# A change to a kernel

A Trainium2 kernel in Tile for eight cores. Each change is traced through the code before it is run; then its result is given, and at the end why.

## The inputs

From the reference program:

~~~python
D_MODEL = 2048
BATCH = 1
SEQ = 256
DEPTH = 1
GRID_W = 64
CTX_LEN = 256
DA_HEADS = 8
DA_HEAD_DIM = 64
DA_V = 2 * DA_HEAD_DIM
MLA_HEADS = 8
MLA_Q_RANK = 512
MLA_KV_RANK = 256
MLA_NOPE = 128
MLA_ROPE = 64
MLA_V = 128
MLA_SCALE = (MLA_NOPE + MLA_ROPE) ** -0.5
ROPE_DIM = 64
ROPE_THETA = 10000.0
FFN_HIDDEN = -(-8 * D_MODEL // (3 * 256)) * 256
Q_BLOCK = 128
EPS = 1e-6
DA_Q_W = DA_HEADS * 2 * DA_HEAD_DIM
DA_K_W = DA_HEADS * 2 * DA_HEAD_DIM
DA_V_W = DA_HEADS * DA_V
_IN_SIZES = (DA_Q_W, DA_K_W, DA_V_W, MLA_Q_RANK, MLA_KV_RANK, MLA_ROPE, D_MODEL, D_MODEL)
_IN_SPLITS = tuple(sum(_IN_SIZES[:i + 1]) for i in range(len(_IN_SIZES) - 1))
IN_W = sum(_IN_SIZES)
kernel_name = "hybrid_diffattn_mla_gated_dit_block"
_drawn_inputs = setup_float32
def setup_float32(seed: int = 0) -> dict:
    key = jax.random.key(0)
    ks = jax.random.split(key, 22)
    f32 = jnp.float32
    def w(k, shape, fan_in):
        return jax.random.normal(k, shape, f32) * fan_in ** -0.5
    def gain(k, shape):
        return 1.0 + 0.02 * jax.random.normal(k, shape, f32)
    return {
        "x": jax.random.normal(ks[0], (BATCH, SEQ, D_MODEL), f32),
        "c": jax.random.normal(ks[1], (BATCH, D_MODEL), f32),
        "ctx": jax.random.normal(ks[2], (BATCH, CTX_LEN, D_MODEL), f32),
        "c_ctx": jax.random.normal(ks[3], (D_MODEL,), f32),
        "w_ada": w(ks[4], (DEPTH, D_MODEL, 6 * D_MODEL), D_MODEL),
        "b_ada": 0.01 * jax.random.normal(ks[5], (DEPTH, 6 * D_MODEL), f32),
        "norm1_g": gain(ks[6], (DEPTH, D_MODEL)),
        "norm2_g": gain(ks[7], (DEPTH, D_MODEL)),
        "w_in": w(ks[8], (DEPTH, D_MODEL, IN_W), D_MODEL),
        "da_lambda": 0.1 * jax.random.normal(ks[9], (DEPTH, 4, DA_HEAD_DIM), f32),
        "da_subln_g": gain(ks[10], (DEPTH, DA_V)),
        "mla_q_norm_g": gain(ks[11], (DEPTH, MLA_Q_RANK)),
        "mla_kv_norm_g": gain(ks[12], (DEPTH, MLA_KV_RANK)),
        "w_uq": w(ks[13], (DEPTH, MLA_Q_RANK, MLA_HEADS * (MLA_NOPE + MLA_ROPE)), MLA_Q_RANK),
        "w_ukv": w(ks[14], (DEPTH, MLA_KV_RANK, MLA_HEADS * (MLA_NOPE + MLA_V)), MLA_KV_RANK),
        "w_o_da": w(ks[15], (DEPTH, DA_HEADS * DA_V, D_MODEL), DA_HEADS * DA_V),
        "w_o_mla": w(ks[16], (DEPTH, MLA_HEADS * MLA_V, D_MODEL), MLA_HEADS * MLA_V),
        "w_out": w(ks[17], (DEPTH, D_MODEL, D_MODEL), D_MODEL),
        "w_ffn_gate": w(ks[18], (DEPTH, D_MODEL, FFN_HIDDEN), D_MODEL),
        "w_ffn_up": w(ks[19], (DEPTH, D_MODEL, FFN_HIDDEN), D_MODEL),
        "w_ffn_down": w(ks[20], (DEPTH, FFN_HIDDEN, D_MODEL), FFN_HIDDEN),
        "final_norm_g": gain(ks[21], (D_MODEL,)),
    }
def setup_float32(seed=0):
    import zlib
    import numpy as np
    out = dict(_drawn_inputs(seed))
    spreads = {}
    factors = {'b_ada': 3.789,
     'norm1_g': 8.0,
     'norm2_g': 3.873,
     'da_lambda': 8.0,
     'da_subln_g': 24.118,
     'mla_q_norm_g': 8.0,
     'mla_kv_norm_g': 8.0,
     'final_norm_g': 7.496}
    for name, (base, spread) in spreads.items():
        noise = np.random.default_rng([zlib.crc32(name.encode()), seed]).standard_normal(out[name].shape)
        drawn = base * np.exp(spread * noise) if base else spread * noise
        out[name] = __import__('jax').numpy.asarray(drawn.astype(out[name].dtype))
    for name, factor in factors.items():
        out[name] = (out[name] * factor).astype(out[name].dtype)
    return out
def setup_inputs():
    return {k: jnp.asarray(v).astype(jnp.bfloat16) for k, v in setup_float32(0).items()}
~~~

## The kernel

This version passes the check below.

~~~python
import contextlib
import numpy as np
import concourse.bass as bass
from concourse import mybir
BF = mybir.dt.bfloat16
F16 = mybir.dt.float16
F32 = mybir.dt.float32
AF = mybir.ActivationFunctionType
ALU = mybir.AluOpType
AX = mybir.AxisListType
EPS = 1e-6
MLA_SCALE = (128 + 64) ** -0.5
DA_SCALE = 64 ** -0.5
CORES = ("core_a", "core_b", "hbm")
GROUPS = [list(range(8))]
def input_shard_spec():
    return {
        "x": (None, None, CORES),
        "ctx": (None, None, CORES),
        "w_uq": (None, None, CORES),
        "w_ukv": (None, None, CORES),
        "w_o_da": (None, None, CORES),
        "w_o_mla": (None, None, CORES),
        "w_out": (None, None, CORES),
        "w_ffn_gate": (None, None, CORES),
        "w_ffn_up": (None, None, CORES),
        "w_ffn_down": (None, CORES, None),
        "norm1_g": (None, CORES),
        "norm2_g": (None, CORES),
        "final_norm_g": (CORES,),
    }
def _tables():
    t = np.arange(256)
    inv = 10000.0 ** (-np.arange(16, dtype=np.float32) / 16)
    row = (t // 64).astype(np.float32)
    col = (t % 64).astype(np.float32)
    cos = np.zeros((128, 256), np.float32)
    sin = np.zeros((128, 256), np.float32)
    rot = np.zeros((128, 128), np.float32)
    for i in range(128):
        d = i % 64
        pos = row if d < 32 else col
        f = d % 16
        cos[i] = np.cos(pos * inv[f])
        sin[i] = np.sin(pos * inv[f])
        if d % 32 < 16:
            rot[i + 16, i] = -1.0
        else:
            rot[i - 16, i] = 1.0
    return cos, sin, rot
def kernel(tc, ins, outs):
    nc = tc.nc
    out = outs[0]
    V, S, G, T = nc.vector, nc.scalar, nc.gpsimd, nc.tensor
    SP = nc.sync
    cos_np, sin_np, rot_np = _tables()
    cst = np.concatenate([np.eye(128, dtype=np.float32), cos_np, sin_np, rot_np], axis=1)
    cst = np.ascontiguousarray(cst).astype(np.float16)
    d_id = nc.inline_tensor(np.ascontiguousarray(cst[:, 0:128]), name="c_id")
    d_cst = nc.inline_tensor(np.ascontiguousarray(cst[:, 128:]), name="c_cst")
    SYNC = mybir.DependencyInfo(mybir.DependencyClass.Sync, mybir.DependencyReason.DATA)
    chain = []
    def gated(inst, gate):
        if gate is not None:
            tc.add_manual_dep(inst.ins, gate.ins.name, SYNC, reason="an exchange goes first")
        return inst
    def bulk(inst, gate=None):
        gated(inst, gate)
        if len(chain) >= 3:
            tc.add_manual_dep(inst.ins, chain[-3].ins.name, SYNC, reason="keep the DMA queues short for the exchanges")
        chain.append(inst)
        return inst
    with contextlib.ExitStack() as es:
        P = es.enter_context(tc.sbuf_pool(name="P", bufs=1))
        W2 = es.enter_context(tc.sbuf_pool(name="W2", bufs=2))
        PS = es.enter_context(tc.psum_pool(name="PS", bufs=8))
        Ep = es.enter_context(tc.sbuf_pool(name="E", bufs=1))
        ET = mybir.EngineType
        es.enter_context(tc.manual_schedule(engines={ET.SP, ET.PE, ET.Activation, ET.DVE, ET.Pool}))
        def ps(shape, dt=F32):
            return PS.tile(shape, dt, tag="ps", name="ps")
        class Exchange:
            def __init__(self, dsts):
                self.dsts, self.i, self.incs = dsts, 0, []
                self.cc = es.enter_context(contextlib.ExitStack())
                self.h = self.cc.enter_context(tc.collective(replica_groups=GROUPS, shared_outs=dsts, sems=len(dsts)))
            def send(self, src, **pat):
                n_ = len(self.incs)
                pat = pat or dict(repeat="R p f -> S p R f")
                self.incs.append(self.h.remote_dma_broadcast_einops(self.dsts[n_], src, remote_sem=self.h.sems[n_], **pat))
            def wait(self, n=None):
                end = len(self.incs) if n is None else self.i + n
                while self.i < end:
                    self.h.wait_inc(self.h.sems[self.i], self.incs[self.i], acquire=[self.dsts[self.i]])
                    self.i += 1
            def close(self):
                self.wait()
                self.cc.close()
        pid_sp = SP.partition_id()
        xo = P.tile([128, 4, 256], BF, name="xo")
        for i, n_ in ((2, "x"), (0, "ctx")):
            S.dma_start(out=xo[:, i:i + 2, :], in_=ins[n_][0].rearrange("(t p) c -> p t c", p=128))
        id16 = P.tile([128, 128], F16, name="id16")
        S.dma_start(out=id16[:], in_=d_id[:, :])
        stgc = P.tile([32, 128], BF, name="stgc")
        G.dma_start(out=stgc[0:16, :], in_=ins["c"][0, :].rearrange("(k p) -> k p", p=128))
        G.dma_start(out=stgc[16:32, :], in_=ins["c_ctx"][:].rearrange("(k p) -> k p", p=128))
        stgb = P.tile([14, 128], BF, name="stgb")
        S.dma_start(out=stgb[12:14, :], in_=ins["norm1_g"][0, :].rearrange("(b p) -> b p", p=128))
        ssa = P.tile([128, 8, 4], F32, name="ssa")
        hT = Ep.tile([128, 2, 2, 8, 256], F16, name="hT", offset=86528)
        lata = Ep.tile([128, 2, 8, 256], F16, name="lata", offset=102912)
        omla = P.tile([128, 8, 256], BF, name="omla")
        odaa = P.tile([128, 8, 256], BF, name="odaa")
        ma = Ep.tile([128, 2, 8, 256], BF, name="ma", offset=57344)
        ua = P.tile([128, 2, 8, 257], BF, name="ua")
        sta2 = P.tile([128, 8, 2], F32, name="sta2")
        xa = Exchange([ssa[:]] + [hT[:, i // 2, i % 2] for i in range(4)] + [lata[:, 1], lata[:, 0], omla[:], odaa[:], ma[:, 0], ma[:, 1], ua[:, 0], ua[:, 1], sta2[:]])
        stg = P.tile([9, 128], BF, name="stg")
        mhalf = P.tile([128, 4], F32, name="mhalf")
        V.memset(mhalf[:], -0.5)
        onesb = P.tile([128, 1], BF, name="onesb")
        V.memset(onesb[:], 1.0)
        ones32 = P.tile([128, 128], F32, name="ones32")
        V.memset(ones32[:], 1.0)
        wd5 = Ep.tile([128, 2048], BF, name="wd5", offset=65536)
        V.memset(wd5[64:128, :], 0.0)
        hh = P.tile([128, 6, 256], BF, name="hh")
        V.memset(hh[64:128, 5, :], 0.0)
        for dst, src in (
            (stg[0:2, :], ins["norm2_g"][0, :].rearrange("(b p) -> b p", p=128)),
            (stg[2:3, :], ins["da_subln_g"][0:1, :]),
            (stg[3:7, :], ins["mla_q_norm_g"][0, :].rearrange("(s p) -> s p", p=128)),
            (stg[7:9, :], ins["mla_kv_norm_g"][0, :].rearrange("(s p) -> s p", p=128)),
        ):
            G.dma_start(out=dst, in_=src)
        w_ada, w_in = ins["w_ada"], ins["w_in"]
        def ada_load(j, off, gate=None, at=0):
            t = Ep.tile([128, 16, 256], BF, name=f"ada{j}", offset=off)
            for h in range(2):
                bulk(SP.dma_start(
                    out=t[:, 8 * h:8 * h + 8, :],
                    in_=w_ada[0, 1024 * h:1024 * h + 1024, bass.ds(pid_sp * 256 + j * 2048, 256)].rearrange("(k p) c -> p k c", p=128),
                ), gate if h == at else None)
            return t
        def win_load(name, c0, stride, n, off, gate=None, halves=None):
            t = Ep.tile([128, 16, n], BF, name=name, offset=off)
            halves = halves or (2 if n > 128 else 1)
            for h in range(halves):
                r = 2048 // halves
                bulk(SP.dma_start(
                    out=t[:, 16 // halves * h:16 // halves * (h + 1), :],
                    in_=w_in[0, r * h:r * (h + 1), bass.ds(pid_sp * stride + c0, n)].rearrange("(k p) c -> p k c", p=128),
                ), gate if h == 0 else None)
            return t
        ada = {}
        ada[1] = ada_load(1, 0)
        SP.dma_start(
            out=stgb[0:12, :],
            in_=ins["b_ada"][0, :].rearrange("(j c) -> j c", j=6)[:, bass.ds(pid_sp * 256, 256)].rearrange("j (b p) -> j b p", p=128),
        )
        def to_columns(rows, n, name):
            pv = ps([128, n], BF)
            T.transpose(pv[:], rows[:], ident[0:n, 0:n])
            v = P.tile([128, n], F32, name=name)
            V.tensor_copy(v[:], pv[:])
            return v
        ident = P.tile([128, 128], BF, name="ident")
        V.tensor_copy(ident[:], id16[:])
        ssx = P.tile([128, 4], F32, name="ssx")
        def own_stats(i):
            junk = W2.tile([128, 256], BF, name="junk")
            return V.scalar_tensor_tensor(junk[:], xo[:, i, :], 1.0, xo[:, i, :], op0=ALU.mult, op1=ALU.mult, accum_out=ssx[:, i:i + 1])
        def warm(n):
            p = ps([128, 256])
            for _ in range(n):
                T.matmul(p[:], ident[:], xo[:, 0, :], start=True, stop=True)
        for i in (2, 3, 0, 1):
            stats_done = own_stats(i)
        vecc = to_columns(stgc, 32, "vecc")
        cth = P.tile([128, 32], F32, name="cth")
        S.activation(cth[:], vecc[:], AF.Tanh, scale=0.5)
        xa.send(ssx[:])
        xa.wait()
        ada[0] = ada_load(0, 8192, stats_done)
        wlat = win_load("wlat", 3072, 128, 128, 40960)
        csil = P.tile([128, 16, 2], F16, name="csil")
        cs2 = P.tile([128, 32], F32, name="cs2")
        V.scalar_tensor_tensor(cs2[:], cth[:], 1.0, vecc[:], op0=ALU.add, op1=ALU.mult)
        V.tensor_scalar(csil[:].rearrange("p k s -> p s k"), cs2[:].rearrange("p (s k) -> p s k", s=2), 0.5, None, op0=ALU.mult)
        def ada_mv(j, n):
            pp = [ps([128, 2]) for _ in range(2)]
            for k in range(16):
                for b in range(2):
                    T.matmul(pp[b][:, 0:n], ada[j][:, k, b * 128:(b + 1) * 128], csil[:, k, 0:n], start=(k == 0), stop=(k == 15))
            return pp
        msx = P.tile([128, 4], F32, name="msx")
        V.tensor_reduce(msx[:], ssa[:].rearrange("p r t -> p t r"), axis=AX.X, op=ALU.add)
        V.tensor_scalar(msx[:], msx[:], 1.0 / 2048, EPS, op0=ALU.mult, op1=ALU.add)
        rsx = P.tile([128, 4], F32, name="rsx")
        G.tensor_tensor(rsx[:], msx[:], mhalf[:], op=ALU.pow)
        vecb = to_columns(stgb, 14, "vecb")
        bada, g1n = vecb[:, 0:12].rearrange("p (j b) -> p j b", j=6), vecb[:, 12:14]
        modm = P.tile([128, 2, 2, 2], F32, name="modm")
        bt = P.tile([128, 2], F32, name="bt")
        V.tensor_scalar(bt[:], bada[:, 1, :], 1.0, None, op0=ALU.add)
        pp = ada_mv(1, 2)
        dgx = P.tile([128, 4, 128], F16, name="dgx")
        for i in (2, 3, 0, 1):
            V.tensor_scalar(dgx[:, i, :], id16[:], rsx[:, i:i + 1], None, op0=ALU.mult)
        for b in range(2):
            V.tensor_scalar(modm[:, :, 0, b], pp[b][:, 0:2], bt[:, b:b + 1], g1n[:, b:b + 1], op0=ALU.add, op1=ALU.mult)
        pt = [ps([128, 512]) for _ in range(2)]
        for i in (2, 3, 0, 1):
            for b in range(2):
                T.matmul(pt[b][:, i * 128:(i + 1) * 128], xo[:, i, b * 128:(b + 1) * 128], dgx[:, i, :], start=True, stop=True)
        pp = ada_mv(0, 2)
        for b in range(2):
            V.tensor_scalar(modm[:, :, 1, b], pp[b][:, 0:2], bada[:, 0, b:b + 1], None, op0=ALU.add)
        hb = Ep.tile([128, 2, 2, 256], F16, name="hb", offset=113664)
        for st in range(2):
            src = [pt[b][:, (1 - st) * 256:(1 - st) * 256 + 256] for b in range(2)]
            V.tensor_scalar(hb[:, st, 0, :], src[0], modm[:, st, 0, 0:1], modm[:, st, 1, 0:1], op0=ALU.mult, op1=ALU.add)
            hb_done = S.activation(hb[:, st, 1, :], src[1], AF.Identity, bias=modm[:, st, 1, 1:2], scale=modm[:, st, 0, 1:2])
        for i in range(4):
            xa.send(hb[:, i // 2, i % 2, :])
        xa.wait()
        wk = win_load("wk", 1024, 128, 128, 45056, hb_done, 2)
        wuqr = Ep.tile([128, 4, 192], BF, name="wuqr", offset=125440)
        bulk(SP.dma_start(out=wuqr[:], in_=ins["w_uq"][0].rearrange("(s p) c -> p s c", p=128)))
        wukvr = Ep.tile([128, 2, 256], BF, name="wukvr", offset=127488)
        SP.dma_start(out=wukvr[:], in_=ins["w_ukv"][0].rearrange("(s p) c -> p s c", p=128))
        warm(18)
        vecg = to_columns(stg, 9, "vecg")
        g2n, gda, gql, gkl = vecg[:, 0:2], vecg[:, 2:3], vecg[:, 3:7], vecg[:, 7:9]
        gda8 = P.tile([128, 1], F32, name="gda8")
        V.tensor_scalar(gda8[:], gda, 0.8, None, op0=ALU.mult)
        def proj(w, c0, m, st):
            p = ps([128, 256])
            for b in range(2):
                for R in range(8):
                    T.matmul(p[0:m, :], w[:, 2 * R + b, c0:c0 + m], hT[:, st, b, R, :], start=(b == 0 and R == 0), stop=(b == 1 and R == 7))
            return p
        lat = Ep.tile([128, 2, 256], F16, name="lat", offset=117760)
        kT = Ep.tile([128, 512], F16, name="kT", offset=118784)
        qT = Ep.tile([128, 256], F16, name="qT", offset=122880)
        vda = Ep.tile([128, 4, 128], BF, name="vda", offset=119808)
        p = proj(wlat, 0, 128, 0)
        S.copy(lat[:, 1, :], p[:])
        p = proj(wlat, 0, 128, 1)
        lat_done = V.tensor_copy(lat[:, 0, :], p[:])
        xa.send(lat[:, 1, :])
        xa.send(lat[:, 0, :])
        xa.wait()
        cstt = P.tile([128, 640], F16, name="cstt")
        bulk(SP.dma_start(out=cstt[:], in_=d_cst[:, :]), lat_done)
        cosT, sinT, rot = cstt[:, 0:256], cstt[:, 256:512], cstt[:, 512:640]
        wuq = P.tile([128, 4, 192], F16, name="wuq")
        wukv = P.tile([128, 2, 256], F16, name="wukv")
        wv = win_load("wv", 2048, 128, 128, 49152)
        wga = win_load("wga", 3904, 256, 256, 69632)
        wq = win_load("wq", 0, 128, 128, 53248)
        lamr = P.tile([128, 4, 64], BF, name="lamr")
        SP.dma_start(out=lamr[:], in_=ins["da_lambda"][0:1, :, :].broadcast_to([128, 4, 64]))
        gfr = P.tile([128, 256], BF, name="gfr")
        SP.dma_start(out=gfr[:], in_=ins["final_norm_g"][:].rearrange("(o c) -> o c", o=1).broadcast_to([128, 256]))
        wgb = win_load("wgb", 3904 + 2048, 256, 256, 77824)
        womla = P.tile([128, 8, 256], BF, name="womla")
        bulk(SP.dma_start(out=womla[:], in_=ins["w_o_mla"][0, :, :].rearrange("(k p) c -> p k c", p=128)))
        woda = P.tile([128, 8, 256], BF, name="woda")
        bulk(SP.dma_start(out=woda[:], in_=ins["w_o_da"][0, :, :].rearrange("(k p) c -> p k c", p=128)))
        wout = P.tile([128, 16, 256], BF, name="wout")
        for h in range(2):
            bulk(SP.dma_start(out=wout[:, 8 * h:8 * h + 8, :], in_=ins["w_out"][0, 1024 * h:1024 * h + 1024, :].rearrange("(k p) c -> p k c", p=128)))
        ada[2] = ada_load(2, 0)
        ada[4] = ada_load(4, 8192)
        def rope_raw(psrc, m):
            raw = W2.tile([128, 256], F16, name="rraw", bufs=3)
            S.copy(raw[0:m, :], psrc)
            return raw
        def rope_rot(raw, m):
            pr = ps([128, 256])
            T.matmul(pr[0:m, :], rot[0:m, 0:m], raw[0:m, :], start=True, stop=True)
            return pr[0:m, :]
        def rope_mix(dst, pa, pr, m):
            t1 = W2.tile([128, 256], F32, name="rt1")
            t2 = W2.tile([128, 256], F32, name="rt2")
            V.tensor_tensor(t1[0:m, :], pa, cosT[0:m, :], op=ALU.mult)
            V.tensor_tensor(t2[0:m, :], pr, sinT[0:m, :], op=ALU.mult)
            V.tensor_tensor(dst, t1[0:m, :], t2[0:m, :], op=ALU.add)
        latx = lata[:, 1]
        for i in range(4):
            V.tensor_scalar(wuq[:, i, :], wuqr[:, i, :], gql[:, i:i + 1], None, op0=ALU.mult)
        pkx, pkc = ps([128, 256]), ps([128, 256])
        for h in range(2):
            for st, p in ((0, pkx), (1, pkc)):
                for k in range(8 * h, 8 * h + 8):
                    T.matmul(p[:], wk[:, k, :], hT[:, st, k % 2, k // 2, :], start=(k == 0), stop=(k == 15))
        rawk = rope_raw(pkx[:], 128)
        S.copy(kT[:, 0:256], pkc[:])
        for i in range(2):
            S.activation(wukv[:, i, :], wukvr[:, i, :], AF.Copy, scale=gkl[:, i:i + 1])
        skv = Ep.tile([128, 2, 2, 256], BF, name="sqkv", offset=113664)
        V.tensor_tensor(skv[:], lata[:, :, 4:6, :], lata[:, :, 4:6, :], op=ALU.mult)
        pqr = ps([64, 256])
        for i in range(4):
            T.matmul(pqr[:], wuq[:, i, 128:192], latx[:, i, :], start=(i == 0), stop=(i == 3))
        rawq = rope_raw(pqr[:], 64)
        pqn = ps([128, 256])
        for i in range(4):
            T.matmul(pqn[:], wuq[:, i, 0:128], latx[:, i, :], start=(i == 0), stop=(i == 3))
        qn = Ep.tile([128, 256], F16, name="qn", offset=123392)
        S.copy(qn[:], pqn[:])
        pst = ps([128, 4])
        for t in range(4):
            for i in range(2):
                T.matmul(pst[:, t:t + 1], skv[:, t // 2, i, (t % 2) * 128:(t % 2) * 128 + 128], onesb[:], start=(i == 0), stop=(i == 1))
        msl = P.tile([128, 6], F32, name="msl")
        rl = P.tile([128, 6], F32, name="rl")
        V.tensor_scalar(msl[:, 2:6], pst[:], 1.0 / 256, EPS, op0=ALU.mult, op1=ALU.add)
        G.tensor_tensor(rl[:, 2:6], msl[:, 2:6], mhalf[:, 0:4], op=ALU.pow)
        kr = Ep.tile([64, 512], F16, name="kr", offset=124416)
        V.tensor_copy(kr[:, 0:256], lata[0:64, 0, 6, :])
        prkr = rope_rot(latx[:, 6, :], 64)
        rope_mix(kr[:, 256:512], latx[0:64, 6, :], prkr, 64)
        vml = Ep.tile([128, 4, 128], BF, name="vml", offset=120832)
        kn = Ep.tile([128, 512], F16, name="kn", offset=121856)
        ktks = []
        for t in range(4):
            pkv = ps([128, 256])
            for i in range(2):
                T.matmul(pkv[:], lata[:, t // 2, 4 + i, (t % 2) * 128:(t % 2) * 128 + 128], wukv[:, i, :], start=(i == 0), stop=(i == 1))
            ktk = W2.tile([128, 128], F16, name="ktk", bufs=4)
            V.tensor_scalar(ktk[:], pkv[:, 0:128], rl[:, 2 + t:3 + t], None, op0=ALU.mult)
            S.activation(vml[:, t, :], pkv[:, 128:256], AF.Copy, scale=rl[:, 2 + t:3 + t])
            ktks.append(ktk)
        pr = rope_rot(rawq, 64)
        qr = Ep.tile([64, 256], F16, name="qr", offset=123904)
        rope_mix(qr[:], rawq[0:64, :], pr, 64)
        prk = rope_rot(rawk, 128)
        sq = Ep.tile([128, 4, 256], BF, name="sqq", offset=111104)
        S.activation(sq[:], latx[:, 0:4, :], AF.Square)
        def smax_exp(psc, scale):
            mx = W2.tile([128, 1], F32, name="mx", bufs=6)
            V.tensor_reduce(mx[:], psc[:], axis=AX.X, op=ALU.max)
            nb = W2.tile([128, 1], F32, name="nb", bufs=6)
            V.tensor_scalar(nb[:], mx[:], scale, -1.0, op0=ALU.mult, op1=ALU.mult)
            pe = W2.tile([128, 512], BF, name="pe", bufs=6)
            sm = W2.tile([128, 1], F32, name="sm", bufs=6)
            S.activation(pe[:], psc[:], AF.Exp, bias=nb[:], scale=scale, accum_out=sm[:])
            return pe, sm
        def smax_diag(sm, extra):
            r = W2.tile([128, 1], F32, name="rr", bufs=6)
            V.reciprocal(r[:], sm[:])
            dg = W2.tile([128, 128], BF, name="dg", bufs=6)
            if extra is None:
                V.tensor_scalar(dg[:], ident[:], r[:], None, op0=ALU.mult)
            else:
                V.tensor_scalar(dg[:], ident[:], r[:], extra[:], op0=ALU.mult, op1=ALU.mult)
            return dg
        def transpose_probs(parts, name, off):
            aT = Ep.tile([128, 4, 256], BF, name=name, offset=off)
            for h in range(2):
                pa = ps([128, 2, 256])
                for kk in range(2):
                    kt = 2 * h + kk
                    for t in range(2):
                        for i, (pe, dg) in enumerate(parts[t]):
                            T.matmul(pa[:, kk, t * 128:(t + 1) * 128], pe[:, kt * 128:(kt + 1) * 128], dg[:],
                                     start=(i == 0), stop=(i == len(parts[t]) - 1))
                if h == 0:
                    V.tensor_copy(aT[:, 0:2, :], pa[:])
                else:
                    S.copy(aT[:, 2:4, :], pa[:])
            return aT
        def vproj(i):
            p = ps([128, 128])
            st, t = (1, i) if i < 2 else (0, i - 2)
            for b in range(2):
                for R in range(8):
                    T.matmul(p[:], hT[:, st, b, R, t * 128:(t + 1) * 128], wv[:, 2 * R + b, :], start=(b == 0 and R == 0), stop=(b == 1 and R == 7))
            return p
        tg = P.tile([128, 4, 256], BF, name="tg")
        def gate(i, w, b):
            p = proj(w, b * 128, 128, 0)
            S.activation(tg[:, i, :], p[:], AF.Tanh, scale=0.5)
        def put_vda(i, p):
            S.copy(vda[:, i, :], p[:])
        put_vda(0, vproj(0))
        ptk = ps([128, 512], F16)
        for t in range(4):
            T.transpose(ptk[:, t * 128:(t + 1) * 128], ktks[t][:], id16[:])
        V.tensor_copy(kn[:], ptk[:])
        put_vda(1, vproj(1))
        pst = ps([128, 2])
        for t in range(2):
            for i in range(4):
                T.matmul(pst[:, t:t + 1], sq[:, i, t * 128:(t + 1) * 128], onesb[:], start=(i == 0), stop=(i == 3))
        V.tensor_scalar(msl[:, 0:2], pst[:], 1.0 / 512, EPS, op0=ALU.mult, op1=ALU.add)
        G.tensor_tensor(rl[:, 0:2], msl[:, 0:2], mhalf[:, 0:2], op=ALU.pow)
        rq = P.tile([128, 2], F32, name="rq")
        V.tensor_scalar(rq[:], rl[:, 0:2], MLA_SCALE, None, op0=ALU.mult)
        psm = []
        for t in range(2):
            psc = ps([128, 512])
            T.matmul(psc[:], qn[:, t * 128:(t + 1) * 128], kn[:], start=True, stop=False)
            T.matmul(psc[:], qr[:, t * 128:(t + 1) * 128], kr[:], start=False, stop=True)
            psm.append(psc)
        rope_mix(kT[:, 256:512], rawk[:], prk, 128)
        em = [smax_exp(psm[t], rq[:, t:t + 1]) for t in range(2)]
        dm = [smax_diag(em[t][1], None) for t in range(2)]
        put_vda(2, vproj(2))
        put_vda(3, vproj(3))
        pq = proj(wq, 0, 128, 0)
        raw = rope_raw(pq[:], 128)
        aT = transpose_probs([[(em[t][0], dm[t])] for t in range(2)], "aTm", 127488)
        pr = rope_rot(raw, 128)
        rope_mix(qT[:], raw[:], pr, 128)
        gate(0, wga, 0)
        po = ps([128, 256])
        for kt in range(4):
            T.matmul(po[:], vml[:, kt, :], aT[:, kt, :], start=(kt == 0), stop=(kt == 3))
        oml = P.tile([128, 256], BF, name="oml")
        V.tensor_copy(oml[:], po[:])
        xa.send(oml[:])
        def da_scores(t):
            r = []
            for s in range(2):
                psc = ps([128, 512])
                T.matmul(psc[:], qT[64 * s:64 * s + 64, t * 128:(t + 1) * 128], kT[64 * s:64 * s + 64, :], start=True, stop=True)
                r.append(psc)
            return r
        ed = [smax_exp(p, DA_SCALE) for t in range(2) for p in da_scores(t)]
        gate(1, wga, 1)
        lprod = P.tile([128, 2, 64], F32, name="lprod")
        lr = lamr[:].rearrange("p (a b) d -> p a b d", b=2)
        V.tensor_tensor(lprod[:], lr[:, :, 0, :], lr[:, :, 1, :], op=ALU.mult)
        lsum = P.tile([128, 2], F32, name="lsum")
        V.tensor_reduce(lsum[:], lprod[:], axis=AX.X, op=ALU.add)
        lexp = P.tile([128, 2], F32, name="lexp")
        S.activation(lexp[:], lsum[:], AF.Exp)
        nlam = P.tile([128, 1], F32, name="nlam")
        V.scalar_tensor_tensor(nlam[:], lexp[:, 1:2], -0.2, lexp[:, 0:1], op0=ALU.add, op1=ALU.subtract)
        dd = [smax_diag(ed[i][1], nlam if i % 2 else None) for i in range(4)]
        gate(2, wgb, 0)
        p3 = ps([128, 256])
        def gate3(b):
            for R in range(8):
                T.matmul(p3[:], wgb[:, 2 * R + b, 128:256], hT[:, 0, b, R, :], start=(b == 0 and R == 0), stop=(b == 1 and R == 7))
        gate3(0)
        aT = transpose_probs([[(ed[2 * t][0], dd[2 * t]), (ed[2 * t + 1][0], dd[2 * t + 1])] for t in range(2)], "aTd", 125440)
        gate3(1)
        S.activation(tg[:, 3, :], p3[:], AF.Tanh, scale=0.5)
        msd = P.tile([128, 2], F32, name="msd")
        pos = []
        for t in range(2):
            po = ps([128, 128])
            for kt in range(4):
                T.matmul(po[:], aT[:, kt, t * 128:(t + 1) * 128], vda[:, kt, :], start=(kt == 0), stop=(kt == 3))
            junk = W2.tile([128, 128], BF, name="junk2")
            S.activation(junk[:], po[:], AF.Square, accum_out=msd[:, t:t + 1])
            pos.append(po)
        V.tensor_scalar(msd[:], msd[:], 1.0 / 128, EPS, op0=ALU.mult, op1=ALU.add)
        rsd = P.tile([128, 2], F32, name="rsd")
        G.tensor_tensor(rsd[:], msd[:], mhalf[:, 0:2], op=ALU.pow)
        xa.wait()
        ons = []
        for t in range(2):
            on = W2.tile([128, 128], BF, name="on")
            V.tensor_scalar(on[:], pos[t][:], rsd[:, t:t + 1], None, op0=ALU.mult)
            ons.append(on)
        m2 = Ep.tile([128, 2, 256], F32, name="m2", offset=118784)
        def merge_b(b):
            pb = ps([128, 256])
            for k in range(8):
                T.matmul(pb[:], womla[:, k, b * 128:(b + 1) * 128], omla[:, k, :], start=(k == 0), stop=(k == 7))
            V.scalar_tensor_tensor(m2[:, b, :], tg[:, 2 + b, :], 1.0, pb[:], op0=ALU.add, op1=ALU.mult)
        merge_b(0)
        m1 = Ep.tile([128, 2, 256], F32, name="m1", offset=115712)
        pt = ps([128, 256], BF)
        for t in range(2):
            T.transpose(pt[:, t * 128:(t + 1) * 128], ons[t][:], ident[:])
        oda = P.tile([128, 256], BF, name="oda")
        oda_done = V.tensor_scalar(oda[:], pt[:], gda8[:], None, op0=ALU.mult)
        xa.send(oda[:])
        ada[3] = ada_load(3, 16384, oda_done, 1)
        merge_b(1)
        pt = ps([128, 2, 256], BF)
        for b in range(2):
            for t in range(2):
                T.transpose(pt[:, b, t * 128:(t + 1) * 128], xo[:, 2 + t, b * 128:(b + 1) * 128], ident[:])
        xoT = P.tile([128, 2, 256], BF, name="xoT")
        V.tensor_copy(xoT[:], pt[:])
        xa.wait()
        g1h = P.tile([128, 2], F32, name="g1h")
        A2 = P.tile([128, 2], F32, name="A2")
        u = P.tile([128, 2, 257], BF, name="u")
        pp = ada_mv(2, 1)
        for b in range(2):
            V.tensor_scalar(g1h[:, b:b + 1], pp[b][:, 0:1], bada[:, 2, b:b + 1], 0.5, op0=ALU.add, op1=ALU.mult)
        pp = ada_mv(4, 1)
        for b in range(2):
            V.tensor_scalar(A2[:, b:b + 1], pp[b][:, 0:1], bada[:, 4, b:b + 1], 1.0, op0=ALU.add, op1=ALU.add)
        V.tensor_tensor(A2[:], A2[:], g2n, op=ALU.mult)
        gA = P.tile([128, 2], F32, name="gA")
        V.tensor_tensor(gA[:], A2[:], g1h[:], op=ALU.mult)
        xoA = Ep.tile([128, 2, 256], F32, name="xoA", offset=121856)
        for b in range(2):
            V.tensor_scalar(xoA[:, b, :], xoT[:, b, :], A2[:, b:b + 1], None, op0=ALU.mult)
        wgu0 = Ep.tile([128, 16, 512], BF, name="wgu0", offset=28672)
        wgu1 = Ep.tile([128, 16, 896], BF, name="wgu1", offset=0)
        def ffn_load(tl, c0, n_, up, gate=None, hs=(0, 1)):
            w = ins["w_ffn_up"] if up else ins["w_ffn_gate"]
            for h in hs:
                bulk(SP.dma_start(
                    out=tl[:, 8 * h:8 * h + 8, up * n_:(up + 1) * n_],
                    in_=w[0, 1024 * h:1024 * h + 1024, c0:c0 + n_].rearrange("(k p) c -> p k c", p=128),
                ), gate if h == hs[0] else None)
        ffn_load(wgu0, 0, 256, 0, None, (0,))
        m = P.tile([128, 2, 256], BF, name="m")
        for b in range(2):
            pa = ps([128, 256])
            for k in range(8):
                T.matmul(pa[:], woda[:, k, b * 128:(b + 1) * 128], odaa[:, k, :], start=(k == 0), stop=(k == 7))
            V.scalar_tensor_tensor(m1[:, b, :], tg[:, b, :], 1.0, pa[:], op0=ALU.add, op1=ALU.mult)
            m_done = V.tensor_tensor(m[:, b, :], m1[:, b, :], m2[:, b, :], op=ALU.add)
            xa.send(m[:, b, :])
        xa.wait()
        ffn_load(wgu0, 0, 256, 0, m_done, (1,))
        ffn_load(wgu0, 0, 256, 1, None, (0,))
        pp = ada_mv(3, 1)
        for b in range(2):
            V.tensor_scalar(u[:, b, 256:257], pp[b][:, 0:1], bada[:, 3, b:b + 1], None, op0=ALU.add)
        x1 = Ep.tile([128, 2, 256], F32, name="x1", offset=123904)
        sx = Ep.tile([128, 2, 256], BF, name="sx", offset=125952)
        pws = [ps([128, 256]) for _ in range(2)]
        for b in range(2):
            for o in range(2):
                for R in range(8):
                    T.matmul(pws[o][:], wout[:, 2 * R + b, o * 128:(o + 1) * 128], ma[:, b, R, :], start=(b == 0 and R == 0), stop=(b == 1 and R == 7))
                if b == 1:
                    u_done = V.scalar_tensor_tensor(u[:, o, 0:256], pws[o][:], gA[:, o:o + 1], xoA[:, o, :], op0=ALU.mult, op1=ALU.add)
                    V.scalar_tensor_tensor(x1[:, o, :], pws[o][:], g1h[:, o:o + 1], xoT[:, o, :], op0=ALU.mult, op1=ALU.add)
                    xa.send(u[:, o, :])
                    S.activation(sx[:, o, :], x1[:, o, :], AF.Square)
        ffn_load(wgu0, 0, 256, 1, u_done, (1,))
        ffn_load(wgu1, 256, 448, 0)
        ffn_load(wgu1, 256, 448, 1)
        wd = Ep.tile([128, 5, 2048], BF, name="wd", offset=45056)
        for i in range(5):
            bulk(SP.dma_start(out=wd[:, i, :], in_=ins["w_ffn_down"][0, 128 * i:128 * i + 128, :]))
        bulk(SP.dma_start(out=wd5[0:64, :], in_=ins["w_ffn_down"][0, 640:704, :]))
        ada[5] = ada_load(5, 86528)
        def row_sums(sqt, name):
            pst = ps([128, 2])
            for t in range(2):
                for b in range(2):
                    T.matmul(pst[:, t:t + 1], sqt[:, b, t * 128:(t + 1) * 128], onesb[:], start=(b == 0), stop=(b == 1))
            dst = P.tile([128, 2], F32, name=name)
            V.tensor_copy(dst[:], pst[:])
            return dst
        def row_rstd(sta, name):
            sr = P.tile([128, 2], F32, name=name + "r")
            V.tensor_reduce(sr[:], sta[:].rearrange("p r t -> p t r"), axis=AX.X, op=ALU.add)
            V.tensor_scalar(sr[:], sr[:], 1.0 / 2048, EPS, op0=ALU.mult, op1=ALU.add)
            rr = P.tile([128, 2], F32, name=name + "rr")
            G.tensor_tensor(rr[:], sr[:], mhalf[:, 0:2], op=ALU.pow)
            return rr
        st2 = row_sums(sx, "st2")
        xa.send(st2[:])
        warm(16)
        xa.close()
        x1h = Ep.tile([128, 2, 256], BF, name="x1h", offset=121856)
        x1l = Ep.tile([128, 2, 256], BF, name="x1l", offset=122880)
        V.tensor_copy(x1h[:], x1[:])
        V.tensor_tensor(x1l[:], x1[:], x1h[:], op=ALU.subtract)
        wg5 = Ep.tile([128, 16, 128], BF, name="wg5", offset=111360)
        def ffn_half(p, i, up, b):
            for R in range(8):
                k = 2 * R + b
                if i < 2:
                    w = wgu0[:, k, up * 256 + i * 128:up * 256 + i * 128 + 128]
                elif i < 5:
                    c = up * 448 + (i - 2) * 128
                    w = wgu1[:, k, c:c + 128]
                else:
                    w = wg5[:, k, :]
                T.matmul(p[:], w, ua[:, b, R, :], start=(b == 0 and R == 0), stop=(b == 1 and R == 7))
        rb = Ep.tile([128, 256], F32, name="rb", offset=126976)
        def ffn_evac(i, pg, pu):
            bg = W2.tile([128, 2], F32, name="bg")
            zg = W2.tile([128, 256], F32, name="zg")
            sg = W2.tile([128, 256], F32, name="sg")
            zu = W2.tile([128, 256], F32, name="zu")
            V.tensor_copy(bg[:, 0:1], pg[:, 256:257])
            V.tensor_tensor(zg[:], pg[:, 0:256], rb[:], op=ALU.mult)
            if i < 5:
                S.activation(sg[:], zg[:], AF.Silu, bias=bg[:, 0:1])
                V.tensor_copy(bg[:, 1:2], pu[:, 256:257])
                V.tensor_tensor(zu[:], pu[:, 0:256], rb[:], op=ALU.mult)
                V.scalar_tensor_tensor(hh[:, i, :], zu[:], bg[:, 1:2], sg[:], op0=ALU.add, op1=ALU.mult)
            else:
                S.activation(sg[64:128, :], zg[0:64, :], AF.Silu, bias=bg[0:64, 0:1])
                V.scalar_tensor_tensor(hh[0:64, 5, :], zg[64:128, :], bg[64:128, 0:1], sg[64:128, :], op0=ALU.add, op1=ALU.mult)
        acc = {(i, up): ps([128, 257]) for i in range(2) for up in range(2)}
        for b in range(2):
            for i in range(2):
                ffn_half(acc[i, 0], i, 0, b)
        r2 = row_rstd(sta2, "n2")
        dgf = W2.tile([128, 2, 128], F32, name="dgf", bufs=1)
        for t in range(2):
            V.tensor_scalar(dgf[:, t, :], ident[:], r2[:, t:t + 1], None, op0=ALU.mult)
        for i in range(2):
            for b in range(2):
                ffn_half(acc[i, 1], i, 1, b)
        prb = ps([128, 256])
        for t in range(2):
            T.matmul(prb[:, t * 128:(t + 1) * 128], ones32[:], dgf[:, t, :], start=True, stop=True)
        V.tensor_copy(rb[:], prb[:])
        ffn_evac(0, acc[0, 0], acc[0, 1])
        ffn_evac(1, acc[1, 0], acc[1, 1])
        mids = [[ps([128, 257]) for _ in range(2)] for _ in range(3)]
        for up in range(2):
            for i in range(2, 5):
                for b in range(2):
                    ffn_half(mids[i - 2][up], i, up, b)
                if up == 1:
                    if i == 2:
                        V.tensor_copy(wg5[:, :, 0:64], wgu1[:, :, 384:448])
                        V.tensor_copy(wg5[:, :, 64:128], wgu1[:, :, 832:896])
                    ffn_evac(i, mids[i - 2][0], mids[i - 2][1])
        p = ps([128, 257])
        for b in range(2):
            ffn_half(p, 5, 0, b)
        ffn_evac(5, p, p)
        PIECES = ((0, 128), (128, 64), (192, 64))
        dra, ya, sta, ygs, osb, dps = [], [], [], [], [], []
        for i, (lo, n) in enumerate(PIECES):
            dra.append(Ep.tile([128, 8, 2 * n], BF, name=f"dra{i}", offset=94720 + 32 * lo))
            dps.append(Ep.tile([128, 8, 2 * n], BF, name=f"dp{i}", offset=69632 + 32 * lo))
            ya.append(Ep.tile([n, 8, 256], BF, name=f"ya{i}", offset=4096 * i))
            osb.append(Ep.tile([n, 2048], BF, name=f"osb{i}", offset=12288 + 4096 * i))
            ygs.append(P.tile([n, 256], BF, name=f"yg{i}"))
            sta.append(P.tile([n, 8, 2], F32, name=f"sta3{i}"))
        rstd = [None] * len(PIECES)
        xc = Exchange([dra[0][:], dra[1][:], sta[0][:], ya[0][:], sta[1][:], ya[1][:], dra[2][:], sta[2][:], ya[2][:]])
        g2v = P.tile([128, 2], F32, name="g2v")
        dg2 = P.tile([128, 2, 128], F16, name="dg2")
        def down(i, g0, g1):
            lo, n = PIECES[i]
            per = 512 // n
            ng = 16 // per
            dflat = dps[i][:].rearrange("p s f -> p (s f)")
            for g in range(g0, g1):
                if i == 0 and g == 0:
                    pds = [ps([128, 128]) for _ in range(4)]
                    for ks in (range(5), (5,)):
                        for o in range(4):
                            for k in ks:
                                w = wd[:, k, o * 128:(o + 1) * 128] if k < 5 else wd5[:, o * 128:(o + 1) * 128]
                                T.matmul(pds[o][:], w, hh[:, k, lo:lo + n], start=(k == 0), stop=(k == 5))
                    for o in range(4):
                        (V.tensor_copy if o % 2 == 0 else S.copy)(dflat[:, o * 128:(o + 1) * 128], pds[o][:])
                    continue
                halves = 2 if g == ng - 1 else 1
                pd = [ps([128, 512 // halves]) for _ in range(halves)]
                for q in range(per):
                    dst = pd[q * halves // per][:, (q % (per // halves)) * n:(q % (per // halves) + 1) * n]
                    o = g * per + q
                    for k in range(6):
                        w = wd[:, k, o * 128:(o + 1) * 128] if k < 5 else wd5[:, o * 128:(o + 1) * 128]
                        T.matmul(dst, w, hh[:, k, lo:lo + n], start=(k == 0), stop=(k == 5))
                if g < ng - 1:
                    (V.tensor_copy if g % 2 == 0 else S.copy)(dflat[:, g * 512:(g + 1) * 512], pd[0][:])
                else:
                    S.copy(dflat[:, g * 512:g * 512 + 256], pd[0][:])
                    V.tensor_copy(dflat[:, g * 512 + 256:(g + 1) * 512], pd[1][:])
            if g1 == ng:
                xc.send(dps[i][:], rearrange="R p S f -> S p R f")
        def total_res(i):
            lo, n = PIECES[i]
            pq = [ps([n, 128]) for _ in range(2)]
            for b in range(2):
                T.matmul(pq[b][:], x1h[:, b, lo:lo + n], ident[:], start=True, stop=False)
                T.matmul(pq[b][:], x1l[:, b, lo:lo + n], ident[:], start=False, stop=False)
            return pq
        def total(i, pq):
            lo, n = PIECES[i]
            st = P.tile([n, 2], F32, name=f"st3{i}")
            for b in range(2):
                for R in range(8):
                    T.matmul(pq[b][:], dra[i][:, R, b * n:(b + 1) * n], dg2[:, b, :], start=False, stop=(R == 7))
                junk = W2.tile([128, 256], BF, name="junk")
                S.activation(junk[0:n, 0:128], pq[b][:], AF.Square, accum_out=st[:, b:b + 1])
                yg_done = V.tensor_tensor(ygs[i][:, b * 128:(b + 1) * 128], pq[b][:], gfr[0:n, b * 128:(b + 1) * 128], op=ALU.mult)
            xc.send(st[:])
            xc.send(ygs[i][:])
            return yg_done
        def scale(i):
            n = PIECES[i][1]
            sr = P.tile([n, 1], F32, name=f"sr3{i}")
            V.tensor_reduce(sr[:], sta[i][:].rearrange("p r t -> p (r t)"), axis=AX.X, op=ALU.add)
            V.tensor_scalar(sr[:], sr[:], 1.0 / 2048, EPS, op0=ALU.mult, op1=ALU.add)
            rr = P.tile([n, 1], F32, name=f"rr3{i}")
            G.tensor_tensor(rr[:], sr[:], mhalf[0:n, 0:1], op=ALU.pow)
            rstd[i] = rr
        def store(i):
            lo, n = PIECES[i]
            yflat = ya[i][:].rearrange("p r c -> p (r c)")
            V.tensor_scalar(osb[i][:, 0:1600], yflat[:, 0:1600], rstd[i][:], None, op0=ALU.mult)
            S.activation(osb[i][:, 1600:2048], yflat[:, 1600:2048], AF.Copy, scale=rstd[i][:])
            return lambda gate: gated(SP.dma_start(out=out[0, lo:lo + n, :], in_=osb[i][:]), gate)
        down(0, 0, 4)
        pp = ada_mv(5, 1)
        for b in range(2):
            V.tensor_scalar(g2v[:, b:b + 1], pp[b][:, 0:1], bada[:, 5, b:b + 1], None, op0=ALU.add)
        for b in range(2):
            V.tensor_scalar(dg2[:, b, :], id16[:], g2v[:, b:b + 1], None, op0=ALU.mult)
        xc.wait()
        down(1, 0, 2)
        total(0, total_res(0))
        xc.wait(1)
        xc.wait(1)
        scale(0)
        xc.wait(1)
        down(2, 0, 1)
        total(1, total_res(1))
        down(2, 1, 2)
        store(0)(None)
        xc.wait(1)
        scale(1)
        xc.wait(1)
        pq = total_res(2)
        xc.wait(1)
        put = store(1)
        put(total(2, pq))
        xc.wait(1)
        scale(2)
        xc.close()
        store(2)(None)
~~~

## The check

Each version is built for the chip and then run in the instruction-level simulator with its race detector on. The run must end, and the outputs must be finite and agree with the reference within bounds. A version can fail by a data race, a semaphore race, a deadlock, NaN or inf, wrong values, a read of memory that it has not written, or a refusal by the build. The simulator fills memory that was never written with NaN and refuses most reads of bytes that still belong to an earlier tile. Tile gives a tile its slot at its first write; tiles of one tag take their slots in the order in which the code first writes them, while other ready work may be reordered; a deadlock over slots is found when the kernel is built. The race detector takes semaphore waits and drains, with what follows from them, as order. Queue order serves between TensorE's matmuls and transposes, except in the row-tile case below; on another engine it does not order a compute instruction's write after an earlier compute instruction's read, whatever the distance. It also counts as data races, when nothing orders them, two engines on one PSUM bank and 32-partition quadrant, reads included; two matmuls from different row tiles of one tiling mode into one bank and quadrant; and two Pool instructions in which different Q7 cores both read or both write the same 16 partitions, the cores being counted from each operand's start partition. A wait on an engine's compute instruction covers its earlier compute instructions. Most reads of SBUF or PSUM bytes last written under another tensor's name are refused, padding included.

## Change 1, to the kernel above

~~~diff
--- before.py
+++ after.py
@@ -566,10 +566,7 @@
             rr = P.tile([128, 2], F32, name=name + "rr")
             G.tensor_tensor(rr[:], sr[:], mhalf[:, 0:2], op=ALU.pow)
             return rr
-        st2 = row_sums(sx, "st2")
-        xa.send(st2[:])
-        warm(16)
-        xa.close()
+        warm(10)
         x1h = Ep.tile([128, 2, 256], BF, name="x1h", offset=121856)
         x1l = Ep.tile([128, 2, 256], BF, name="x1l", offset=122880)
         V.tensor_copy(x1h[:], x1[:])
@@ -606,6 +603,9 @@
         for b in range(2):
             for i in range(2):
                 ffn_half(acc[i, 0], i, 0, b)
+            if b == 0:
+                xa.send(row_sums(sx, "st2")[:])
+                xa.close()
         r2 = row_rstd(sta2, "n2")
         dgf = W2.tile([128, 2, 128], F32, name="dgf", bufs=1)
         for t in range(2):
~~~

### Trace

1. Hunks in order.
   - Hunk 1 removes `st2 = row_sums(sx, "st2")`, `xa.send(st2[:])`, `warm(16)` and `xa.close()` from before the `x1h`/`x1l` split. It puts `warm(10)` there. It touches two `ps` tiles, that of `row_sums` and that of `warm`, the last `xa` send, and every outstanding `xa` wait.
   - Hunk 2 adds `if b == 0: xa.send(row_sums(sx, "st2")[:])` and `xa.close()` inside the gate loop, after both `i` trips of b = 0. It touches `sx`, one `ps` tile, `sta2`, and the waits for `ua[:, 0]`, `ua[:, 1]` and `sta2`.

2. Send numbering. The destinations of `xa` are: 0 `ssa`, 1 to 4 `hT`, 5 and 6 `lata`, 7 `omla`, 8 `odaa`, 9 and 10 `ma`, 11 and 12 `ua`, 13 `sta2`. The `u` loop sends 11 and 12. The moved send is still the fourteenth, so it takes index 13, `sta2[:]`. Shapes agree: `st2` is [128, 2] and `sta2` is [128, 8, 2]. Numbering is unchanged.

3. Waits that go with the removed block. The last `xa.wait()` before the hunk follows the `m` sends. At that point `len(self.incs)` is 11, so the loop runs up to i = 10 and leaves `self.i` at 11. The `u` sends raise the length to 13 and no wait follows them. In the old text `xa.close()` ran i = 11, 12, 13, with `acquire=[self.dsts[self.i]]` naming `ua[:, 0]`, `ua[:, 1]` and `sta2` before any FFN matmul.

4. New order by hand. Trip b = 0, i = 0 calls `ffn_half(acc[0, 0], 0, 0, 0)`. For R = 0, 1, ..., 7 it issues `T.matmul(p[:], w, ua[:, b, R, :], ...)` and reads `ua[:, 0, 0, :]` through `ua[:, 0, 7, :]`. Trip i = 1 reads the same eight blocks. Only then does `xa.close()` perform `wait_inc(sems[11], ...)`. Trip b = 1 reads `ua[:, 1]` after the waits.
   Question: does anything order the b = 0 reads behind arrival of `ua[:, 0]`?

5. Candidate closers.
   - `warm(10)` reads only `ident` and `xo`. It takes time but waits for nothing from a peer.
   - The PE does depend on this core's `u` work through `x1` and `sx` in `row_sums`, which now stands after the b = 0 reads. That would cover only local work anyway.
   - The weights `wgu0` gate the matmuls on local loads; `bulk(...)` with `u_done` follows the local VectorE write of `u`. A peer's transfer is not part of it.
   - If the local send were itself counted as a writer of `ua`, it would still cover one core's share. Blocks R from the other seven cores land through their DMAs, and only semaphore 11 reports them. The Trainium skill's DMA page says that only the full completion count shows the data has landed.

   None of these orders the reads against the remote writes. Sixteen TensorE reads of `ua[:, 0]` are therefore unordered with remote DMA writes to the same SBUF bytes, on all eight cores.

6. What those bytes hold. `ua` comes from pool `P` with `bufs=1` and no instruction writes it locally. A read ahead of arrival meets NaN fill. With late arrival or early arrival the missing order is the same. How the builder treats a shared output read before its acquire is not visible in the printed lines.

7. Remaining places: PSUM. Four `acc` tiles are named, but two are first written in the b = 0 trips. The `pst` tile of `row_sums` is written next and is evacuated by `V.tensor_copy(dst[:], pst[:])`, then `acc[0, 1]` and `acc[1, 1]` follow. Four accumulators, `pst` and later `prb` make six, under `bufs=8`. No slot cycle arises, and b = 1 continues the open groups in their own banks.

8. Remaining places: memory overlays. `sx` occupies 125952 to 126976 and is now read later. `rb` starts at 126976 and `x1l` ends at 123904, so neither overwrites it. `wg5` at 111360 is written much later. These reads stay valid.

9. Deadlock question. Each core's send of `st2` depends on local matmuls and its own `sx` only, and `xa.close()` follows it. No core needs another's `sta2` to issue its own, so there is no cycle. `row_rstd(sta2, "n2")` still comes after the close.

10. Weighing. The unordered b = 0 reads of `ua[:, 0]` exist on every schedule. A never-written read is the alternative face of the same fault if the read beats every arrival. The forecast is a data race between TensorE reads and the peers' remote DMA writes.

Verdict before the run: it fails with a data race (chance of passing: 4 in 100).

### Result

The version failed with a data race.

~~~text
concourse.bass_interp.WorkerRaceCondition: Worker process crashed during simulation: 1 (exit code 1), 2 (exit code 1), 3 (exit code 1), 4 (exit code 1), 5 (exit code 1), 6 (exit code 1), 7 (exit code 1), 8 (exit code 1)
Worker 1 raised bass_rust.RaceCondition: Multi-core race on ua_126: prior op issued by core 0, current op issued by core 0 (detected on core 0)
READ(ua_126) without proper synchronization with prior op WRITE(ua_126) that updates collective_11_88 to 2, but this READ only waited on collective_11_88 >= 0.
Prior Instruction I-1082 :  PL RemoteDMABroadcastHostgenTriggerAnt wait:S[DVE_88]>=108 out=[dt.bfloat16@ua_126_set:[[4112, 128], [1, 2056]]] in=[dt.bfloat16@u_905_set:[[514, 128], [1, 257]]] contiguous_bytes=514 remote_sem=112 remote_sem_name=collective_11_88 local_sem_update=SyncUpdate(sync_type='semaphore', id=127, ant_name='DMAHOSTGEN0_88', update_mode='sem-add-imm', update_value=16, update_reg=None) src_stride_d=0 src_stride_i=262144 src_stride_j=0 dst_stride_s=514 dst_stride_i=262144 dst_stride_j=0 dim_i=128 dim_j=1 dst_shared=False cce=0 cce_dtype=0 replica_group_size=8 port_peer_only=Fa [cut]
Current Instruction I-1132 :  PE Matmult wait:S[DVE_88]>=97 out=[dt.float32@ps_1128_set:[[257, 128], [1, 257]]] in=[dt.bfloat16@ua_126_set:[[4112, 128], [1, 257]], dt.bfloat16@wgu0_984_set:[[8192, 128], [1, 128]]] start_tensor_calc=True stop_tensor_calc=False tile_size=(128, 128) tile_position=(0, 0) ldweights=False  layer=timed_kernel
Prior Instruction Traceback:
File "kernel.py", line 544, in kernel
xa.send(u[:, o, :])
File "kernel.py", line 90, in send
self.incs.append(self.h.remote_dma_broadcast_einops(self.dsts[n_], src, remote_sem=self.h.sems[n_], **pat))
Current Instruction Traceba
~~~

## Trying a fix

Steps 4 and 5 found this. Current I-1132, a PE Matmult, reads `ua[:, 0]` having waited only for `collective_11_88 >= 0`, while I-1082, the broadcast of `xa.send(u[:, o, :])`, raises it to 2. The wait for index 11 must precede the gate loop.

~~~diff
--- before.py
+++ after.py
@@ -568,4 +568,5 @@
             return rr
         warm(10)
+        xa.wait(1)
         x1h = Ep.tile([128, 2, 256], BF, name="x1h", offset=121856)
         x1l = Ep.tile([128, 2, 256], BF, name="x1l", offset=122880)
~~~

At this line `self.i` is 11, so `xa.wait(1)` declares exactly the count of `ua[:, 0]` before its sixteen reads per core. `xa.close()` then takes 12 and 13 before the b = 1 reads and `row_rstd`. No peer's `u` send needs `st2`, so no cycle arises. The moved `row_sums` takes one more PSUM slot between open groups, and `sx` keeps its bytes. A second fault hidden behind the first remains possible but seems unlikely. Chance of passing: 91 in 100.

The patched version passed the check.

The run confirms the forecast: the patched version passed, though it was not run on a chip. The patch cures the fault. The sixteen b = 0 gate matmuls over `ua[:, 0]`, the first of its 88 reads per core and not all of them, now wait for its count, while `ua[:, 1]` and `sta2` stay with the moved `xa.close()`. No line of the change is given up. The overlap lost of reading `ua[:, 0]` before its arrival was never valid. No other place needs mending.

## Why change 1 failed

The deciding rule is that of `acquire`: a declared wait holds this core's later accesses of the acquired buffer, and no access that the code writes before it. Each of eight senders adds 2, so the full count is 16. Before the change `xa.close()` stood ahead of `acc` and its first matmul. A chip is harmed too: nothing printed holds these reads until the peers' blocks arrive, so stale bytes can be multiplied (not run).

The trace in hindsight. The forecast before the first run was right, and for the right cause. Steps 3 and 4 decided it.

Step 6 is false in "no instruction writes it locally": I-1082, issued by core 0, lists ua_126 as its output on core 0. For the same reason step 5 misleads where it supposes that the local send would cover one core's share, and step 10 is too narrow where it names only the peers' writes: the reported pair is core 0's own broadcast into its own `ua` and core 0's read, so without the declared wait not even the own block is ordered.

Step 5 rightly rejects the weight loads, but misleads if "`bulk(...)` with `u_done`" is read as a load that these matmuls wait for. That load fills part of the `up` = 1 columns 256 to 511; the b = 0 gate matmuls read columns 0 to 255, whose loads have gates None and `m_done`.

Step 6's doubt about the builder is settled: it builds, and the detector stops the run before any NaN is reported. The patched version bears out steps 7 to 9: the moved `row_sums`, its PSUM tile and the late read of `sx` pass.

To carry over. Where the peers' blocks land through their own DMAs, a dependency on the local send or the local weights does not stand for the peers' data.
